# A change to a kernel

A Trainium2 kernel in raw Bass for eight cores. Each change is traced through the code before it is run; then its result is given, and at the end why.

## The inputs

From the reference program:

~~~python
D_MODEL = 1024
BATCH = 1
SEQ = 1024
DEPTH = 1
CHUNK = 64
PLE_DIM = 256
RET_HEADS = 4
RET_QK_DIM = 64
RET_V_DIM = 128
RET_ROT_BASE = 10000.0
ATT_Q_HEADS = 8
ATT_KV_HEADS = 2
ATT_HEAD_DIM = 64
WINDOW = 128
WINDOW_CHUNKS = WINDOW // CHUNK
ROPE_THETA = 500000.0
ROPE_DIM = ATT_HEAD_DIM // 4
D_FF = 2816
CONV_WIDTH = 3
LN_EPS = 1e-5
RMS_EPS = 1e-6
NEG_INF = -1e30
ALPHA = (2.0 * DEPTH) ** 0.25
BETA = (8.0 * DEPTH) ** -0.25
RET_Q_W = RET_HEADS * RET_QK_DIM
RET_V_W = RET_HEADS * RET_V_DIM
ATT_Q_W = ATT_Q_HEADS * ATT_HEAD_DIM
ATT_KV_W = ATT_KV_HEADS * ATT_HEAD_DIM
IN_WIDTHS = (RET_Q_W, RET_Q_W, RET_V_W, RET_V_W, ATT_Q_W, ATT_KV_W, ATT_KV_W)
IN_SCALES = (1.0, 1.0, BETA, 1.0, 1.0, 1.0, BETA)
IN_SPLITS = tuple(int(s) for s in np.cumsum(IN_WIDTHS)[:-1])
IN_COLS = sum(IN_WIDTHS)
MIX_WIDTH = RET_V_W + ATT_Q_W
kernel_name = "hybrid_retention_swa_sink_layer"
_drawn_inputs = setup_inputs
def setup_inputs(seed: int = 0) -> dict:
    key = jax.random.key(seed)
    ks = jax.random.split(key, 16)
    def nrm(k, shape, scale):
        return jax.random.normal(k, shape, jnp.float32) * scale
    x = nrm(ks[0], (BATCH, SEQ, D_MODEL), 1.0)
    p = nrm(ks[1], (DEPTH, BATCH, SEQ, PLE_DIM), 1.0)
    positions = (jax.random.randint(ks[2], (BATCH, 1), 0, 4096, jnp.int32)
                 + jnp.arange(SEQ, dtype=jnp.int32)[None, :])
    col_scale = jnp.concatenate([jnp.full((w,), s, jnp.float32) for w, s in zip(IN_WIDTHS, IN_SCALES)])
    w_in = nrm(ks[3], (DEPTH, D_MODEL, IN_COLS), D_MODEL ** -0.5) * col_scale
    w_out = nrm(ks[4], (DEPTH, MIX_WIDTH, D_MODEL), MIX_WIDTH ** -0.5 * BETA)
    attn_sinks = nrm(ks[5], (DEPTH, ATT_Q_HEADS), 0.5)
    ln1_g = 1.0 + nrm(ks[6], (DEPTH, D_MODEL), 0.02)
    ln1_b = nrm(ks[7], (DEPTH, D_MODEL), 0.02)
    w_up = nrm(ks[8], (DEPTH, D_MODEL, 2 * D_FF), D_MODEL ** -0.5)
    conv_w = nrm(ks[9], (DEPTH, CONV_WIDTH, 2 * D_FF), CONV_WIDTH ** -0.5)
    conv_b = nrm(ks[10], (DEPTH, 2 * D_FF), 0.02)
    w_down = nrm(ks[11], (DEPTH, D_FF, D_MODEL), D_FF ** -0.5 * BETA)
    ln2_g = 1.0 + nrm(ks[12], (DEPTH, D_MODEL), 0.02)
    ln2_b = nrm(ks[13], (DEPTH, D_MODEL), 0.02)
    w_ple_gate = nrm(ks[14], (DEPTH, D_MODEL, D_MODEL), D_MODEL ** -0.5)
    w_ple_proj = nrm(ks[15], (DEPTH, PLE_DIM, D_MODEL), PLE_DIM ** -0.5)
    return {"x": x, "p": p, "positions": positions, "w_in": w_in, "w_out": w_out,
            "attn_sinks": attn_sinks, "ln1_g": ln1_g, "ln1_b": ln1_b, "w_up": w_up,
            "conv_w": conv_w, "conv_b": conv_b, "w_down": w_down, "ln2_g": ln2_g,
            "ln2_b": ln2_b, "w_ple_gate": w_ple_gate, "w_ple_proj": w_ple_proj}
def setup_inputs(seed=0):
    import zlib
    import numpy as np
    out = dict(_drawn_inputs(seed))
    spreads = {}
    factors = {'attn_sinks': 8.0,
     'ln1_g': 2.9,
     'ln1_b': 3.079,
     'conv_b': 7.234,
     'ln2_g': 3.214,
     'ln2_b': 3.055}
    for name, (base, spread) in spreads.items():
        noise = np.random.default_rng([zlib.crc32(name.encode()), seed]).standard_normal(out[name].shape)
        drawn = base * np.exp(spread * noise) if base else spread * noise
        out[name] = __import__('jax').numpy.asarray(drawn.astype(out[name].dtype))
    for name, factor in factors.items():
        out[name] = (out[name] * factor).astype(out[name].dtype)
    return out
~~~

## The kernel

This version passes the check below. Parts that the changes do not touch are left out, as marked.

~~~python
import itertools
import numpy as np
import concourse.bass as bass
from concourse import mybir
from contextlib import ExitStack
P = 128
CORES = 8
TOKENS = 1024
MODEL = 1024
NK = MODEL // P
CHUNK = 64
RET_HEADS, RET_QK, RET_V = 4, 64, 128
PAIRS = RET_HEADS // 2
Q_HEADS, KV_HEADS, HEAD = 8, 2, 64
GROUP = Q_HEADS // KV_HEADS
FF = 2816
NF = FF // P
ROPE_DIM = HEAD // 4
HALF_R, HALF_A = RET_QK // 2, ROPE_DIM // 2
ALPHA = 2.0 ** 0.25
LN_EPS, RMS_EPS = 1e-5, 1e-6
HALO = 2
QW = P + HALO
WIN = 2 * P
Q0 = WIN - QW
PRE_T = TOKENS // P - 2
W = 512
MASKED = -1e30
WARM_UP = 8
ANGLE_MAGIC = 1.5 * 2.0 ** 23
TWO_PI = (6.28125, 1.9340515136718750e-3, 1.2551362e-6)
PI_BELOW = 3.1415925
A_PERM_R, A_PERM_A = 0, P
A_FREQ_R, A_FREQ_A = 2 * P, 2 * P + 1
A_FREQ_PRE = 2 * P + 2
A_END = A_FREQ_PRE + HALF_R
B_QDEC = 0
B_KDEC = B_QDEC + PAIRS * QW
B_KDEC_PRE = B_KDEC + RET_HEADS
B_SDEC = B_KDEC_PRE + PRE_T * RET_HEADS
B_IDENT = B_SDEC + PAIRS
B_DECAY = B_IDENT + P
B_DECAY_H = B_DECAY + RET_HEADS * P
B_END = B_DECAY_H + RET_HEADS * HALO
C_PREV_MASK, C_HALO_KEEP = 0, 1
S_SINK, S_SINK_H, S_LN1 = 2, 6, 8
S_END = S_LN1 + 2 * NK
UNIT = 2048
SLOTS = 14
PREVIOUS = ["xT0", "xT1", "xT2", "x0", "x1", "x2"]
OTHERS = ["xw", "rk_hi", "x0_hi", "x1_hi", "x2_hi", "kx"]
GATES = 4
UNITS = ["rk", "xw", "rk_hi", "akv", "rq", "aq0", "aq1", "rg0", "rg1", "rv0", "rv1", "xT0", "xT1", "xT2", "x0", "x0_hi",
         "x1", "x1_hi", "x2", "x2_hi", "ple", "kx", "out0", "out1", "out2", "out3"]
LEAD = ["rk", "akv"]
LEAD_CUTS = {"rk": (0, 1, 2, 4, 6, NK), "xw": (0, 1, 2, 4, 6, NK), "akv": (0, 2, 4, 6, NK)}
SLOT = {"akv": 0, "rq": 1, "aq0": 2, "aq1": 3, "rg0": 4, "rg1": 5, "xT0": 6, "xT1": 7, "rk": 8, "rv0": 9, "rv1": 10,
        "rk_hi": 11, "xw": 12, "xT2": 13, "x0": 0, "x1": 1, "x2": 2, "x0_hi": 3, "x1_hi": 4, "x2_hi": 5, "kx": 6, "ple": 7,
        "out0": 8, "out1": 11, "out2": 13, "out3": 3}
TURNS = [4, 5, 1, 2, 0, 6, 9, 10, 8, 11]
GATE_HI = [12, 7, 13, 3]
# ... lines 62 to 64 left out
GATE_PARTS = 4
GATE_FROM = 4
# ... lines 67 to 74 left out
SHARED = [u for u in UNITS if u not in PREVIOUS + OTHERS + LEAD]
def build(nc, lead, xw, x_units, w_units, cst_a_in, cst_q_in, cst_b_in, small_in, pos_in, conv_in, ln2, pT_in, out):
    fp32, f32r = mybir.dt.float32, mybir.dt.float32r
    ALU, ACT, AX = mybir.AluOpType, mybir.ActivationFunctionType, mybir.AxisListType
    ctx = ExitStack()
    with ctx:
        offsets = {}
        place = {"next": nc.sbuf_base + (-nc.sbuf_base) % 64}
        def sb(name, shape, dt=fp32):
            t = nc.alloc_sbuf_tensor_at(name, [P] + list(shape), dt, offset=place["next"])
            offsets[t.name] = place["next"]
            size = 4 * int(np.prod(shape))
            place["next"] += size + (-size) % 32
            assert place["next"] <= nc.sbuf_top, name
            return t
        def over(name, first, shape, dt=fp32):
            return nc.alloc_sbuf_tensor_at(name, [P] + list(shape), dt, offset=offsets[first.name])
        def sem(name):
            return ctx.enter_context(nc.semaphore(name))
# ... lines 94 to 97 left out
        cst_a, cst_b = sb("cst_a", [A_END]), sb("cst_b", [B_END])
        small = sb("small", [S_END])
        conv = sb("conv", [NF, 8])
        ones_rms, ones_ln, alpha_ident = sb("ones_rms", [P]), sb("ones_ln", [P]), sb("alpha_ident", [P])
        minus_half, eps_rms, eps_ln = sb("minus_half", [1]), sb("eps_rms", [1]), sb("eps_ln", [1])
# ... lines 103 to 112 left out
        N_TRIG = 2 * WIN + PRE_T * HALF_R
# ... lines 114 to 116 left out
        rk_raw, rq_raw, aq_raw, ak_raw = (sb("rk_raw", [PAIRS, WIN]), sb("rq_raw", [PAIRS, QW]),
                                          sb("aq_raw", [GROUP, QW]), sb("ak_raw", [WIN]))
# ... lines 119 to 135 left out
        probs, probs_h = sb("probs", [2, 4, P]), sb("probs_h", [KV_HEADS, P])
        probsT, probsT_h = sb("probsT", [2, 4, P]), sb("probsT_h", [KV_HEADS, GROUP * HALO])
        stat = sb("stat", [3, 6, 4])
        y_sq, y_normed, y_rstd = sb("y_sq", [2, 2 * QW]), sb("y_normed", [2, 2 * QW]), sb("y_rstd", [2, 2 * QW])
        k_tables = over("k_tables", y_sq, [2, PRE_T, RET_HEADS, HALF_R])
        assert offsets[y_sq.name] + 4 * 2 * PRE_T * RET_HEADS * HALF_R <= place["next"]
        cos_k, sin_k = k_tables[:, 0, :, :, :], k_tables[:, 1, :, :, :]
        place["end"], place["next"] = place["next"], first_half
        conv_ab, g_ff = sb("conv_ab", [2, 2, P]), sb("g_ff", [2, P])
        g_hi, g_lo = sb("g_hi", [4, P], f32r), sb("g_lo", [4, P], f32r)
        down_hi, down_lo = sb("down_hi", [3, MODEL], f32r), sb("down_lo", [3, MODEL], f32r)
        gains = sb("gains", [2, MODEL])
        bn, mean = sb("bn", [2, 6]), sb("mean", [2])
        var2, rstd2 = sb("var2", [1]), sb("rstd2", [1])
# ... lines 150 to 155 left out
        ident = cst_b[:, B_IDENT:B_DECAY]
# ... lines 157 to 165 left out
        trig_r = (cos[:, 0:WIN], sin[:, 0:WIN])
        trig_a = (cos[:, WIN:2 * WIN], sin[:, WIN:2 * WIN])
        trig_pre = tuple(t[:, 2 * WIN:N_TRIG].rearrange("p (t f) -> p t f", t=PRE_T) for t in (cos, sin))
        banks = [ctx.enter_context(nc.psum_tensor(f"bank{j}", [P, W], fp32)) for j in range(8)]
        def bank(j):
            return banks[j][:, :]
        U_BANK, D_BANK, T_BANK, GATE_BANK = ((6, 7), (0, 2)), (3, 1), (6, 7), (0, 2, 3)
        OUT_BANK, GROUPS = (0, 7, 6), (slice(0, 3), slice(3, 6), slice(6, NK))
        PIECES = (slice(0, W), slice(W, W + W // 2), slice(W + W // 2, 2 * W))
        def before(u):
            return next((v for v in reversed(UNITS[:UNITS.index(u)]) if SLOT[v] == SLOT[u]), None)
        landed = {u: sum(SLOT[v] == SLOT[u] and v not in OTHERS + LEAD for v in UNITS[:n + 1])
                  for n, u in enumerate(UNITS)}
        def unit(u, shape, buffer=slots):
            t = buffer[SLOT[u]][:, :]
            return t.rearrange("p (a b) -> p a b", a=shape[0]) if len(shape) == 2 else \
                t.rearrange("p (a b c) -> p a b c", a=shape[0], b=shape[1])
        unit_in = [sem(f"unit_in{j}") for j in range(SLOTS)]
        lead_in = {u: [sem(f"{u}_in{j}") for j in range(len(c) - 1)] for u, c in LEAD_CUTS.items()}
        cst_a_s, cst_q_s, cst_b_s, pos_s, small_s, conv_s, pT_s, gains_s = (
            sem(n) for n in ("cst_a", "cst_q", "cst_b", "pos", "small", "conv", "pT", "gains"))
        out_s = sem("out")
        filled = sem("filled")
        angle_s, sine_s = sem("angle"), sem("sine")
        proj_rk, proj_ak, proj_rq, proj_aq, proj_v, proj_rg = (
            sem("proj_" + n) for n in ("rk", "ak", "rq", "aq", "v", "rg"))
        raw_rk, raw_ak, raw_rq, raw_aq = (sem("raw_" + n) for n in ("rk", "ak", "rq", "aq"))
        swap_rk, swap_ak, swap_rq, swap_aq = (sem("swap_" + n) for n in ("rk", "ak", "rq", "aq"))
        rot_rk, rot_ak, rot_rq, rot_aq = (sem("rot_" + n) for n in ("rk", "ak", "rq", "aq"))
        v_s, v_even_s, silu_s = sem("v"), sem("v_even"), sem("silu")
        rk_hi_s, rk_lo_s, xT_lo_s, x_lo_s, x_hi_s = (
            sem(n) for n in ("rk_hi", "rk_lo", "xT_lo", "x_lo", "x_hi"))
        pre_proj, pre_read, pre_rot, k_hi_s, k_lo_s = (sem(n) for n in ("pre_proj", "pre_read", "pre_rot", "k_hi", "k_lo"))
        kprev_T, kprev_s = sem("kprev_T"), sem("kprev")
        r_score, r_decayed = sem("r_score"), sem("r_decayed")
# ... lines 201 to 217 left out
        FILLS = 8
        GATE_TASKS = GATES * GATE_PARTS
        def gate_part(q):
            return q // GATE_PARTS, slice(q % GATE_PARTS * (UNIT // GATE_PARTS),
                                          (q % GATE_PARTS + 1) * (UNIT // GATE_PARTS))
        def wait_unit(engine, u):
            engine.wait_ge(unit_in[SLOT[u]], 16 * landed[u])
        def lead_tile(u, j):
            a, b = LEAD_CUTS[u][j:j + 2]
            return slots[SLOT[u]][:, a * WIN:b * WIN]
        def lead_part(u, j):
            a, b = LEAD_CUTS[u][j:j + 2]
            flat, at = (xw, 0) if u == "xw" else (lead, LEAD.index(u) * P * UNIT)
            return flat[at + a * P * WIN:at + b * P * WIN].rearrange("(p c) -> p c", p=P)
        def last_use(u):
            kind = u.rstrip("0123456789")
            j = int(u[len(kind):] or 0)
            return {"rk": (pre_proj, PRE_T), "rk_hi": (pre_proj, PRE_T), "xw": (l_x, 1),
                    "akv": (proj_v, 1), "rq": (proj_rq, 1), "aq": (proj_aq, j + 1), "rg": (proj_rg, j + 1),
                    "rv": (st_done, 1), "kx": (st_done, 1),
                    "xT": (pre_proj, 2 * j + 2),
                    "x": (kx_done, NK), "x0_hi": (kx_done, NK), "x1_hi": (kx_done, NK), "x2_hi": (kx_done, NK),
                    "out": (o_done, (1, 2, 2, 3)[j % 4]), "ple": (ple_done, 1),
                    "up": (u_done, 2 * j + 2), "down": (down_lo_s, 2 * j + 2)}[kind]
        block = ctx.enter_context(nc.Block())
        @block.sync
        def _(sp):
            def load(u):
                if before(u):
                    sp.wait_ge(*last_use(before(u)))
                src = x_units[PREVIOUS.index(u)] if u in PREVIOUS else w_units[SHARED.index(u)]
                sp.dma_start(slots[SLOT[u]][:, :], src).then_inc(unit_in[SLOT[u]], 16)
            for j in range(len(LEAD_CUTS["rk"]) - 1):
                sp.dma_start(lead_tile("rk", j), lead_part("rk", j)).then_inc(lead_in["rk"][j], 16)
                if j == 1:
                    sp.dma_start(posi[:, :], pos_in).then_inc(pos_s, 16)
                if j == 2:
                    sp.dma_start(cst_a[:, :], cst_a_in).then_inc(cst_a_s, 16)
            for j in (0, 2):
                sp.dma_start(lead_tile("akv", j), lead_part("akv", j)).then_inc(lead_in["akv"][j], 16)
            load("rq")
            sp.dma_start(cst_b[:, 0:B_IDENT], cst_q_in).then_inc(cst_q_s, 16)
            for u in ("aq0", "aq1", "rg0", "rg1"):
                load(u)
            sp.dma_start(small[:, :], small_in).then_inc(small_s, 16)
            sp.dma_start(cst_b[:, B_IDENT:B_END], cst_b_in).then_inc(cst_b_s, 16)
            for u in UNITS[UNITS.index("rv0"):UNITS.index("ple")]:
                if u not in OTHERS:
                    load(u)
            sp.dma_start(pT[:, :, :], pT_in).then_inc(pT_s, 16)
            sp.dma_start(conv[:, :, :], conv_in).then_inc(conv_s, 16)
            load("ple")
            for u in UNITS[UNITS.index("out0"):]:
                if u == f"up{NF // 2}":
                    sp.wait_ge(l_mean, 1)
                    sp.dma_start(gains[:, :, :], ln2).then_inc(gains_s, 16)
                load(u)
            for n, cols in enumerate(PIECES):
                sp.wait_ge(gt_add, n + 1)
                sp.dma_start(out[:, cols], o[:, cols]).then_inc(out_s, 16)
            sp.wait_ge(out_s, 16 * len(PIECES))
        @block.tensor
        def _(pe):
            mm = nc.tensor.matmul
            def three(dst, a_hi, a_lo, b_hi, b_lo, first, last):
                mm(dst, a_hi, b_hi, start=first, stop=False)
                mm(dst, a_hi, b_lo, start=False, stop=False)
                return mm(dst, a_lo, b_hi, start=False, stop=last)
            def columns(dst, w, x):
                for k in range(NK):
                    last = mm(dst, w(k), x(k), start=k == 0, stop=k == NK - 1)
                return last
            def tokens(dst, x, w):
                for k in range(NK):
                    last = mm(dst, x(k), w(k), start=k == 0, stop=k == NK - 1)
                return last
            def window(k):
                return xT[:, k, :]
            def queries(k):
                return xT[:, k, Q0:WIN]
            pe.wait_ge(filled, 1)
            for _ in range(WARM_UP):
                mm(bank(6)[:, 0:P], ones_rms[:, :], ones_rms[:, :], start=True, stop=True)
            def lead_piece(u, k):
                if k in LEAD_CUTS[u]:
                    pe.wait_ge(lead_in[u][LEAD_CUTS[u].index(k)], 16)
            rk_w, akv_w = unit("rk", (NK, 256)), unit("akv", (NK, 256))
            RK_BANK = (0, 7)
# ... lines 306 to 313 left out
            for k in range(NK):
# ... lines 315 to 318 left out
                for b in range(2):
                    last = mm(bank(2)[:, b * P:(b + 1) * P], xT[:, k, b * P:(b + 1) * P], akv_w[:, k, P:2 * P],
                              start=k == 0 and b == 0, stop=k == NK - 1 and b == 1, skip_group_check=True)
            last.then_inc(proj_v, 1)
            def project(u, dst, done, between=None):
                wait_unit(pe, u)
                w = unit(u, (NK, 256))
                for n in range(2):
                    last = columns(dst[:, n * QW:(n + 1) * QW], lambda k: w[:, k, n * P:(n + 1) * P], queries)
                    if n == 0 and between is not None:
                        between()
                last.then_inc(done, 1)
            pe.wait_ge(cst_a_s, 16)
            perm_r, perm_a = cst_a[:, A_PERM_R:A_PERM_A], cst_a[:, A_PERM_A:A_FREQ_R]
            pe.wait_ge(raw_rk, 2)
            mm(bank(3), perm_r, rk_raw[:, :, :].rearrange("p n t -> p (n t)"), start=True, stop=True)\
                .then_inc(swap_rk, 1)
            def swap_k():
                pe.wait_ge(raw_ak, 1)
                mm(bank(5)[:, 0:WIN], perm_a, ak_raw[:, :], start=True, stop=True).then_inc(swap_ak, 1)
            def swap_r():
                pe.wait_ge(raw_rq, 1)
                mm(bank(0)[:, 0:2 * QW], perm_r, rq_raw[:, :, :].rearrange("p n t -> p (n t)"), start=True,
                   stop=True).then_inc(swap_rq, 1)
            def swap_q(j):
                pe.wait_ge(raw_aq, j + 1)
                mm(bank((1, 4)[j])[:, 0:2 * QW], perm_a, aq_raw[:, 2 * j:2 * j + 2, :].rearrange("p n t -> p (n t)"),
                   start=True, stop=True).then_inc(swap_aq, 1)
            project("rq", bank(4), proj_rq, swap_k)
            project("aq0", bank(6), proj_aq, swap_r)
            project("aq1", bank(7), proj_aq, lambda: swap_q(0))
            pe.wait_ge(rot_ak, 1)
            project("rg0", bank(5), proj_rg, lambda: swap_q(1))
            project("rg1", bank(6), proj_rg)
            def att_scores():
                pe.wait_ge(rot_rq, 1)
                pe.wait_ge(rot_aq, 2)
                pe.wait_ge(v_s, 1)
                for e in range(2):
                    dst = bank(1 + e).rearrange("p (c g k) -> p c g k", c=2, g=KV_HEADS)
                    runs = [(0, P, CHUNK), (CHUNK, CHUNK, CHUNK)] if e == 0 else [(0, P, P)]
                    for cp in range(2):
                        for at, key, size in runs:
                            last = mm(dst[:, cp, :, at:at + size],
                                      aqT[:, e, 2 * cp:2 * cp + 2, :].rearrange("p c i -> p (c i)"),
                                      akT[:, :, key:key + size], start=True, stop=True)
                    last.then_inc(a_score, 1)
                mm(bank(0)[0:GROUP * HALO, 0:2 * P].rearrange("p (g k) -> p g k", g=KV_HEADS),
                   aqT_h[:, :, :].rearrange("p c i -> p (c i)"), akT[:, :, 0:P], start=True, stop=True)\
                    .then_inc(a_score, 1)
            rv_w = [unit(f"rv{p}", (NK, 256)) for p in range(PAIRS)]
            for b in range(2):
                pe.wait_ge(rot_rk, 1) if b == 0 else pe.wait_ge(rot_aq, 2)
                for p in range(PAIRS):
                    wait_unit(pe, f"rv{p}")
# ... lines 374 to 378 left out
                last.then_inc(proj_v, 1)
            def transpose(dst, src, rows=P):
                return nc.tensor.transpose(dst, src, ident[0:rows, 0:rows])
            pe.wait_ge(cst_b_s, 16)
# ... lines 383 to 392 left out
            PRE_BANK = (7, 0)
            for t in range(PRE_T):
                if t == 0:
                    pe.wait_ge(raw_aq, 2)
                    pe.wait_ge(rk_lo_s, 1)
                elif t == 1:
# ... lines 399 to 460 left out
            def retention_out(h):
                return bank(1 + h // 2)[:, (h % 2) * QW:(h % 2 + 1) * QW]
            def values_of(block, h):
                return rv[:, block, h * RET_V:(h + 1) * RET_V]
# ... lines 465 to 480 left out
            OUT_TILES = [range(g.start, g.stop) for g in GROUPS]
            def out_part(n, heads, first, last):
                for k in heads:
                    for m in OUT_TILES[n]:
                        w = unit(f"out{m // 2}", (NK, 256))
                        i = m - OUT_TILES[n][0]
                        ins = mm(bank(OUT_BANK[n])[:, i * QW:(i + 1) * QW], w[:, k, (m % 2) * P:(m % 2 + 1) * P],
                                 mixT[:, k, :], start=first and k == heads[0] and i == 0,
                                 stop=last and k == heads[-1] and m == OUT_TILES[n][-1], skip_group_check=True)
                return ins
# ... lines 491 to 505 left out
            out_part(1, range(4, 5), True, False)
            pe.wait_ge(filled, FILLS)
            for p in range(PAIRS):
                pe.wait_ge(r_sq, p + 1)
                mm(bank(3 + 2 * p)[:, 0:2 * QW], ones_rms[:, :], y_sq[:, p, :], start=True, stop=True).then_inc(r_ms, 1)
            out_part(1, range(5, NK), False, False)
            wait_unit(pe, "out3")
            out_part(2, range(4, NK), True, False)
            mean_dst = bank(4)[:, 0:QW]
            def mean_part(heads, last):
                for k in heads:
                    ins = mm(mean_dst, w_mean[:, k, :], mixT[:, k, :], start=False, stop=last and k == heads[-1])
                return ins
# ... lines 519 to 525 left out
            pe.wait_ge(r_mix, 2)
            mean_part(range(2, 4), True).then_inc(l_mean, 1)
            for n in range(3):
                out_part(n, range(2, 4), False, True).then_inc(o_done, 1)
            for n in range(3):
                pe.wait_ge(l_sq, n + 1)
# ... lines 532 to 556 left out
            def down(f):
                pe.wait_ge(down_lo_s, f + 1)
                pe.wait_ge(g_hi_s, f + 1)
                def high(half):
                    cols = slice(half * W, (half + 1) * W)
                    mm(bank(D_BANK[half]), g_hi[:, f % 4, :], down_hi[:, f % 3, cols], start=f == 0, stop=False)
                    mm(bank(D_BANK[half]), g_hi[:, f % 4, :], down_lo[:, f % 3, cols], start=False, stop=False)
                    if f == 0:
                        for k in range(4 * half, 4 * half + 4):
                            mm(bank(D_BANK[half])[:, (k % 4) * P:(k % 4 + 1) * P], hT[:, k, HALO:QW],
                               alpha_ident[:, :], start=False, stop=False)
                def low(half):
                    cols = slice(half * W, (half + 1) * W)
                    if half == 0:
                        pe.wait_ge(g_lo_s, f + 1)
                    return mm(bank(D_BANK[half]), g_lo[:, f % 4, :], down_hi[:, f % 3, cols], start=False,
                              stop=f == NF - 1)
# ... lines 574 to 618 left out
        def _(act):
            A = nc.scalar.activation
            steps = {"n": 0}
            def copy(dst, src):
                return A(dst, src, ACT.Copy)
            def split_hi(dst, u):
                act.wait_ge(unit_in[SLOT[u]], 16 * landed[u])
                return copy(dst, slots[SLOT[u]][:, :])
            for j in range(len(LEAD_CUTS["xw"]) - 1):
                act.dma_start(lead_tile("xw", j), lead_part("xw", j)).then_inc(lead_in["xw"][j], 16)
            for j in (1, 3):
                act.dma_start(lead_tile("akv", j), lead_part("akv", j)).then_inc(lead_in["akv"][j], 16)
            act.wait_ge(filled, 1)
            copy(newton[:, 0:P], ones_rms[:, :])
            for n in range(PAIRS):
                act.wait_ge(proj_rk, n + 1)
                copy(rk_raw[:, n, :], bank((0, 7)[n])[:, 0:WIN]).then_inc(raw_rk, 1)
            copy(rk_hi, slots[SLOT["rk"]][:, :]).then_inc(rk_hi_s, 1)
            act.wait_ge(angle_s, 1)
            A(sin[:, :], sin[:, :], ACT.Sin).then_inc(sine_s, 1)
            A(cos[:, :], cos[:, :], ACT.Sin, scale=0.5).then_inc(sine_s, 1)
            act.wait_ge(proj_ak, 1)
            copy(ak_raw[:, :], bank(1)[:, 0:WIN]).then_inc(raw_ak, 1)
            act.wait_ge(proj_v, 1)
            copy(av[:, :, :].rearrange("p b e -> p (b e)"), bank(2)[:, 0:256]).then_inc(v_s, 1)
            act.wait_ge(proj_rq, 1)
            copy(rq_raw[:, :, :].rearrange("p n t -> p (n t)"), bank(4)[:, 0:2 * QW]).then_inc(raw_rq, 1)
            for j in range(2):
                act.wait_ge(proj_aq, j + 1)
                copy(aq_raw[:, 2 * j:2 * j + 2, :].rearrange("p n t -> p (n t)"), bank(6 + j)[:, 0:2 * QW])\
                    .then_inc(raw_aq, 1)
            for j in range(PRE_T // 2):
                split_hi(tall_hi[f"xT{j}"], f"xT{j}").then_inc(x_hi_s, 1)
            def flat_split(j):
                act.wait_ge(*last_use(before(f"x{j}_hi")))
                split_hi(flat_hi[f"x{j}"], f"x{j}").then_inc(x_hi_s, 1)
            def exps(n, src, dst, rows, blocks):
                act.wait_ge(a_max, n + 1)
                for b in range(blocks):
                    A(dst[0:rows, b, :], src[0:rows, b * P:(b + 1) * P], ACT.Exp, bias=stat[0:rows, n, 1, b:b + 1],
                      scale=HEAD ** -0.5, accum_out=stat[0:rows, n, 2, b:b + 1])
                A(stat[0:rows, n, 4, 0:blocks], stat[0:rows, n, 3, 0:blocks], ACT.Exp).then_inc(a_exp, 1)
# ... lines 661 to 670 left out
            for j in range(2):
                act.wait_ge(proj_rg, j + 1)
                A(gate_r[:, 2 * j:2 * j + 2, :].rearrange("p n t -> p (n t)"), bank(5 + j)[:, 0:2 * QW], ACT.Silu)\
                    .then_inc(silu_s, 1)
# ... lines 675 to 683 left out
            for e in range(2):
                copy(mixT[:, 4:8, HALO + e * CHUNK:HALO + (e + 1) * CHUNK],
                     bank(4)[:, e * 256:(e + 1) * 256].rearrange("p (c i) -> p c i", c=GROUP))
            copy(mixT[:, 4:8, 0:HALO], bank(5)[:, 0:8].rearrange("p (c i) -> p c i", c=GROUP)).then_inc(a_mix, 1)
            def take_kx(k):
                act.wait_ge(kx_done, k + 1)
                copy(kx[:, k, :], bank((7, 0)[k % 2])[:, 0:256]).then_inc(kx_s, 1)
# ... lines 691 to 701 left out
            def rsqrt(y, v, eps):
                A(y, v, ACT.Ln, bias=eps).then_inc(act_s, 1)
                steps["n"] += 1
                act.wait_ge(act_s, steps["n"])
                return A(y, y, ACT.Exp, scale=-0.5)
            act.wait_ge(filled, FILLS)
            for p in range(PAIRS):
                act.wait_ge(r_ms, p + 1)
# ... lines 710 to 720 left out
            def down_split(f):
                if f % 2 == 0:
                    wait_unit(act, f"down{f // 2}")
                if f >= 3:
                    act.wait_ge(d_done, f - 2)
                copy(down_hi[:, f % 3, :], unit(f"down{f // 2}", (2, MODEL))[:, f % 2, :]).then_inc(down_hi_s, 1)
            def conv_first(f, part):
                act.wait_ge(u_done, 2 * f + part + 1)
                if f >= 2 and part == 0:
                    act.wait_ge(g_mul, f - 1)
                par = conv[:, f, part * 4:part * 4 + 4]
                A(conv_ab[:, f % 2, part, :], bank(U_BANK[f % 2][part])[:, HALO:QW], ACT.Identity,
                  scale=par[:, 2:3], bias=par[:, 3:4]).then_inc(c_init, 1)
            def gate_high(q):
                j, cols = gate_part(q)
                wait_unit(act, f"gate{j}")
                copy(gate_hi[j][:, cols], slots[SLOT[f"gate{j}"]][:, cols]).then_inc(gate_hi_s, 1)
# ... lines 738 to 747 left out
            act.wait_ge(n_rstd, 1)
            A(diag[:, :], ident, ACT.Identity, scale=rstd2[:, :]).then_inc(n_diag, 1)
            for half in range(2):
                act.wait_ge(n_T, half + 1)
# ... lines 752 to 757 left out
        def _(dve):
            V = nc.vector
            steps = {"n": 0}
            def own(ins):
                ins.then_inc(dve_s, 1)
                steps["n"] += 1
            def settle():
                dve.wait_ge(dve_s, steps["n"])
            def split_lo(dst, src, hi):
                return V.tensor_tensor(dst, src, hi.bitcast(fp32), ALU.subtract)
            def unit_lo(u, hi):
                return split_lo(parts[SLOT[u]][:, :], slots[SLOT[u]][:, :], hi)
            dve.wait_ge(pos_s, 16)
            dve.wait_ge(cst_a_s, 16)
            own(V.tensor_copy(pos[:, :], posi[:, :]))
            settle()
# ... lines 774 to 798 left out
            dve.wait_ge(rk_hi_s, 1)
            split_lo(rk_lo, slots[SLOT["rk"]][:, :], rk_hi).then_inc(rk_lo_s, 1)
            dve.wait_ge(sine_s, 2)
            own(V.tensor_tensor(cos[:, :], cos[:, :], cos[:, :], ALU.mult))
            settle()
            own(V.tensor_scalar(cos[:, :], cos[:, :], -2.0, 1.0, ALU.mult, ALU.add))
            settle()
            def rotate(raw, swapped, trig, toks, n, products_read=None):
                if products_read is not None:
                    dve.wait_ge(*products_read)
                width = toks.stop - toks.start
                c, s = (t[:, toks].unsqueeze(1).to_broadcast([P, n, width]) for t in trig)
                a, b = (t[:, 0:n * width].rearrange("p (n t) -> p n t", n=n) for t in (by_cos, by_sin))
                own(V.tensor_tensor(a, raw, c, ALU.mult))
                own(V.tensor_tensor(b, swapped.rearrange("p (n t) -> p n t", n=n), s, ALU.mult))
                settle()
                return a, b
            dve.wait_ge(raw_rk, 2)
            dve.wait_ge(swap_rk, 1)
            a, b = rotate(rk_raw[:, :, :], bank(3), trig_r, slice(0, WIN), PAIRS)
            V.tensor_tensor(rkT[:, :, :], a, b, ALU.add).then_inc(rot_rk, 1)
            dve.wait_ge(raw_ak, 1)
            dve.wait_ge(swap_ak, 1)
            dve.wait_ge(filled, FILLS)
            a, b = rotate(ak_raw[:, :].unsqueeze(1), bank(5)[:, 0:WIN], trig_a, slice(0, WIN), 1, (rot_rk, 1))
            for g in range(KV_HEADS):
                rows = slice(g * HEAD, (g + 1) * HEAD)
                last = V.tensor_tensor(akT[rows, g, :], a[rows, 0, :], b[rows, 0, :], ALU.add)
            last.then_inc(rot_ak, 1)
            dve.wait_ge(cst_q_s, 16)
            def tables(view, c):
                shape = [P, PRE_T, RET_HEADS, HALF_R]
                return V.tensor_tensor(view, c.unsqueeze(2).to_broadcast(shape),
                                       k_decay_pre.unsqueeze(3).to_broadcast(shape), ALU.mult)
            own(tables(cos_k, trig_pre[0]))
            own(tables(sin_k, trig_pre[1]))
            dve.wait_ge(raw_rq, 1)
            dve.wait_ge(swap_rq, 1)
            a, b = rotate(rq_raw[:, :, :], bank(0)[:, 0:2 * QW], trig_r, slice(Q0, WIN), PAIRS, (rot_ak, 1))
            own(V.tensor_tensor(rq_rot[:, :, :], a, b, ALU.add))
            settle()
            for s in range(2):
                rows = slice(s * RET_QK, (s + 1) * RET_QK)
                last = V.tensor_tensor(rqT[rows, :, s, :], rq_rot[rows, :, :], q_decay[rows, :, :], ALU.mult)
            last.then_inc(rot_rq, 1)
            for j in range(2):
                dve.wait_ge(raw_aq, j + 1)
                dve.wait_ge(swap_aq, j + 1)
                a, b = rotate(aq_raw[:, 2 * j:2 * j + 2, :], bank((1, 4)[j])[:, 0:2 * QW], trig_a, slice(Q0, WIN), 2,
                              (rot_aq, 1) if j else None)
                V.tensor_tensor(aqT_h[:, 2 * j:2 * j + 2, :], a[:, :, 0:HALO], b[:, :, 0:HALO], ALU.add)
                for e in range(2):
                    cols = slice(HALO + e * CHUNK, HALO + (e + 1) * CHUNK)
                    last = V.tensor_tensor(aqT[:, e, 2 * j:2 * j + 2, :], a[:, :, cols], b[:, :, cols], ALU.add)
                last.then_inc(rot_aq, 1)
            def tall_lo(j):
                dve.wait_ge(x_hi_s, j + 1)
                unit_lo(f"xT{j}", tall_hi[f"xT{j}"]).then_inc(xT_lo_s, 1)
            def flat_lo(j):
                dve.wait_ge(x_hi_s, PRE_T // 2 + j + 1)
                unit_lo(f"x{j}", flat_hi[f"x{j}"]).then_inc(x_lo_s, 1)
            tall_lo(0)
            tall_lo(1)
            def att_max(n, scores, snk, rows, blocks):
                s = scores[0:rows, :].rearrange("p (b k) -> p b k", k=P)
                top, neg, rest = (stat[0:rows, n, j, 0:blocks] for j in (0, 1, 3))
                own(V.reduce_max(top, s, AX.X))
                settle()
                own(V.scalar_tensor_tensor(out=top, in0=top, scalar=HEAD ** -0.5, in1=snk, op0=ALU.mult, op1=ALU.max))
                settle()
                own(V.tensor_tensor(rest, snk, top, ALU.subtract))
                settle()
                V.tensor_scalar(neg, top, -1.0, None, ALU.mult).then_inc(a_max, 1)
            def att_normalise(n, dst, rows, blocks):
                dve.wait_ge(a_exp, n + 1)
                total = stat[0:rows, n, 5, 0:blocks]
                own(V.tensor_tensor(total, stat[0:rows, n, 2, 0:blocks], stat[0:rows, n, 4, 0:blocks], ALU.add))
                settle()
                own(V.reciprocal(total, total))
                settle()
                V.tensor_tensor(dst, dst, total.unsqueeze(2).to_broadcast([rows, blocks, P]), ALU.mult)\
                    .then_inc(a_prob, 1)
# ... lines 881 to 897 left out
            def pre_lo(t):
                dve.wait_ge(k_hi_s, t + 1)
                split_lo(k_lo[:, t, :], k_pre[:, t, :], k_hi[:, t, :]).then_inc(k_lo_s, 1)
# ... lines 901 to 922 left out
            V.tensor_tensor(k_prev[:, :].rearrange("p (n d) -> p n d", n=RET_HEADS),
                            bank(3)[:, 0:256].rearrange("p (n d) -> p n d", n=RET_HEADS),
                            k_decay.unsqueeze(2).to_broadcast([P, RET_HEADS, RET_QK]), ALU.mult).then_inc(kprev_s, 1)
            dve.wait_ge(r_score, 1)
            V.tensor_tensor(score[:, :, :], bank(1).rearrange("p (h i) -> p h i", h=RET_HEADS), decayT, ALU.mult)\
# ... lines 928 to 931 left out
            def row_sums(j):
                wait_unit(dve, f"out{j}")
                own(V.reduce_sum(w_sums[:, j, :], unit(f"out{j}", (NK, 256)), AX.X))
# ... lines 935 to 953 left out
            def refine(y, v, eps, tmp):
                own(V.scalar_tensor_tensor(out=tmp, in0=y, scalar=-0.5, in1=y, op0=ALU.mult, op1=ALU.mult))
                settle()
                own(V.scalar_tensor_tensor(out=tmp, in0=v, scalar=eps, in1=tmp, op0=ALU.add, op1=ALU.mult))
                settle()
                own(V.scalar_tensor_tensor(out=y, in0=tmp, scalar=1.5, in1=y, op0=ALU.add, op1=ALU.mult))
                settle()
# ... lines 961 to 982 left out
            def by_tile(x):
                return x.unsqueeze(2).to_broadcast([P, NK, HALO])
# ... lines 985 to 1000 left out
            def down_rest(f):
                dve.wait_ge(down_hi_s, f + 1)
                split_lo(down_lo[:, f % 3, :], unit(f"down{f // 2}", (2, MODEL))[:, f % 2, :], down_hi[:, f % 3, :])\
                    .then_inc(down_lo_s, 1)
            def conv_taps(f, part):
                dve.wait_ge(c_init, 2 * f + part + 1)
                par = conv[:, f, part * 4:part * 4 + 4]
                c = conv_ab[:, f % 2, part, :]
                for back in (1, 2):
                    u = bank(U_BANK[f % 2][part])[:, HALO - back:QW - back]
                    last = V.scalar_tensor_tensor(out=c, in0=u, scalar=par[:, 2 - back:3 - back], in1=c, op0=ALU.mult,
                                                  op1=ALU.add)
                    if back == 1:
                        own(last)
                        settle()
                last.then_inc((c_a, c_done)[part], 1)
# ... lines 1017 to 1029 left out
            def gate_low(q):
                j, cols = gate_part(q)
                dve.wait_ge(gate_hi_s, q + 1)
                split_lo(parts[SLOT[f"gate{j}"]][:, cols], slots[SLOT[f"gate{j}"]][:, cols], gate_hi[j][:, cols])\
                    .then_inc(gate_lo_s, 1)
# ... lines 1035 to 1046 left out
            settle()
            V.tensor_scalar(var2[:, :], mean[:, 1:2], LN_EPS, None, ALU.add).then_inc(n_var, 1)
            dve.wait_ge(gains_s, 16)
            for half in range(2):
# ... lines 1051 to 1071 left out
        def _(pool):
            G = nc.gpsimd
            fills = [(ones_rms[:, :], 1.0 / RET_V), (akT[:, :, :], 0.0), (rqT[:, :, :, :], 0.0),
                     (ones_ln[:, :], 1.0 / MODEL), (minus_half[:, :], -0.5),
                     (eps_rms[:, :], RMS_EPS), (eps_ln[:, :], LN_EPS)]
            for dst, value in fills:
                G.memset(dst, value).then_inc(filled, 1)
            pool.wait_ge(cst_b_s, 16)
            G.tensor_scalar(alpha_ident[:, :], ident, ALPHA, None, ALU.mult).then_inc(filled, 1)
            pool.wait_ge(filled, FILLS)
            def split_lo(dst, src, hi):
                return G.tensor_tensor(dst, src, hi.bitcast(fp32), ALU.subtract)
            def unit_lo(u, hi):
                return split_lo(parts[SLOT[u]][:, :], slots[SLOT[u]][:, :], hi)
            pool.wait_ge(v_s, 1)
            G.tensor_copy(v_even[0:CHUNK, :], av[0:CHUNK, 1, :]).then_inc(v_even_s, 1)
            G.tensor_copy(v_even[CHUNK:P, :], av[CHUNK:P, 0, :]).then_inc(v_even_s, 1)
            pool.wait_ge(v_even_s, 2)
            pool.wait_ge(n_var, 1)
            G.tensor_tensor(rstd2[:, :], var2[:, :], minus_half[:, :], ALU.pow).then_inc(n_rstd, 1)
def constants():
    a = np.zeros((P, A_END), np.float64)
    d = np.arange(P) % RET_QK
    swap_r = np.arange(P) - d + (d + HALF_R) % RET_QK
    swap_a = np.arange(P) - d + np.where(d < ROPE_DIM, (d + HALF_A) % ROPE_DIM, d)
    a[swap_r, A_PERM_R + np.arange(P)] = 1.0
    a[swap_a, A_PERM_A + np.arange(P)] = 1.0
    ret = 10000.0 ** -(np.arange(HALF_R, dtype=np.float32) * np.float32(1 / (HALF_R - 1))).astype(np.float64)
    att = 500000.0 ** -(np.arange(HALF_A, dtype=np.float32) / HALF_A).astype(np.float64)
    a[:, A_FREQ_R] = np.where(d < HALF_R, -1.0, 1.0) * ret[d % HALF_R]
    a[:, A_FREQ_A] = np.where(d < ROPE_DIM, np.where(d < HALF_A, -1.0, 1.0) * att[d % HALF_A], 0.0)
    a[:, A_FREQ_PRE:A_END] = ret
    gamma = 1.0 - 2.0 ** (-5.0 - np.arange(RET_HEADS))
    scale = RET_QK ** -0.5
    b = np.zeros((P, B_END), np.float64)
    b[:, B_IDENT:B_DECAY] = np.eye(P)
    i, j = np.arange(P)[None, :], np.arange(P)[:, None]
    same, later = i // CHUNK == j // CHUNK, i // CHUNK > j // CHUNK
    in_query = np.concatenate([np.arange(P - HALO, P), np.arange(P)])
    to_state = PRE_T * P - 1.0 - np.arange(PRE_T * P).reshape(PRE_T, P).T
    for h, g in enumerate(gamma):
        decay = np.where(same, g ** np.abs(i - j), np.where(later, g ** np.maximum(i - j, 0), 0.0))
        decay = decay * g ** -(i + 1.0) * scale
        b[:, B_DECAY + h * P:B_DECAY + (h + 1) * P] = decay
        b[:, B_DECAY_H + h * HALO:B_DECAY_H + (h + 1) * HALO] = decay[:, P - HALO:P]
        p, s = divmod(h, 2)
        b[s * RET_QK:(s + 1) * RET_QK, B_QDEC + p * QW:B_QDEC + (p + 1) * QW] = g ** (in_query + 1.0)
        b[s * RET_QK:(s + 1) * RET_QK, B_SDEC + p] = g ** P
        b[:, B_KDEC + h] = g ** (P - 1.0 - np.arange(P)) * scale
        b[:, B_KDEC_PRE + h:B_SDEC:RET_HEADS] = g ** to_state * scale
    return a.astype(np.float32), b.astype(np.float32)
def kernel(x, p, positions, w_in, w_out, attn_sinks, ln1_g, ln1_b, w_up, conv_w, conv_b,
# ... lines 1124 to 1131 left out
    def by_partition(w):
        return w.reshape(-1, P, w.shape[1]).transpose(1, 0, 2).reshape(P, -1)
    heads = np.arange(Q_HEADS * HEAD).reshape(KV_HEADS, GROUP, HEAD).transpose(1, 0, 2).reshape(-1)
    aq = w_in[:, 1536 + heads]
# ... lines 1136 to 1146 left out
    def cut(w, u):
        return np.concatenate([w[:, i * WIN:j * WIN].reshape(-1) for i, j in itertools.pairwise(LEAD_CUTS[u])])
# ... lines 1149 to 1155 left out
    cst_a, cst_b = constants()
# ... lines 1157 to 1162 left out
    ln2 = a(np.tile(np.stack([np.asarray(t)[0] for t in (ln2_g, ln2_b)]), (P, 1, 1)))
# ... lines 1164 to 1167 left out
    for c in range(CORES):
        t0 = c * P
        before, window = x_all[t0:t0 + PRE_T * P], x_all[t0 + PRE_T * P:t0 + front + P]
# ... lines 1171 to 1174 left out
        in_maps.append({
# ... lines 1176 to 1178 left out
            "pos_in": a(np.concatenate([np.tile(pos_all[t0 + PRE_T * P:t0 + front + P], (P, 1)),
# ... lines 1180 to 1184 left out
    args = {n: nc.dram_tensor(n, t.shape, mybir.dt.from_np(t.dtype), kind="ExternalInput").ap()
            for n, t in in_maps[0].items()}
    args["out"] = nc.dram_tensor("out", (P, MODEL), mybir.dt.float32, kind="ExternalOutput").ap()
# ... lines 1188 to 1191 left out
~~~

## The check

Each version is built for the chip and then run in the instruction-level simulator with its race detector on. The run must end, and the outputs must be finite and agree with the reference within bounds. A version can fail by a data race, a semaphore race, a deadlock, NaN or inf, wrong values, a read of memory that it has not written, or a refusal by the build. The simulator fills memory that was never written with NaN and refuses most reads of bytes that still belong to an earlier tile.

## Change 1, to the kernel above

~~~diff
--- before.py
+++ after.py
@@ -30,9 +30,7 @@
 ANGLE_MAGIC = 1.5 * 2.0 ** 23
 TWO_PI = (6.28125, 1.9340515136718750e-3, 1.2551362e-6)
 PI_BELOW = 3.1415925
-A_PERM_R, A_PERM_A = 0, P
-A_FREQ_R, A_FREQ_A = 2 * P, 2 * P + 1
-A_FREQ_PRE = 2 * P + 2
+A_FREQ_R, A_FREQ_A, A_FREQ_PRE = 0, 1, 2
 A_END = A_FREQ_PRE + HALF_R
 B_QDEC = 0
 B_KDEC = B_QDEC + PAIRS * QW
@@ -140,6 +138,10 @@
         k_tables = over("k_tables", y_sq, [2, PRE_T, RET_HEADS, HALF_R])
         assert offsets[y_sq.name] + 4 * 2 * PRE_T * RET_HEADS * HALF_R <= place["next"]
         cos_k, sin_k = k_tables[:, 0, :, :, :], k_tables[:, 1, :, :, :]
+        swapped = over("swapped", probs, [2 * WIN + WIN + (PAIRS + GROUP) * QW])
+        rk_sw, ak_sw = swapped[:, 0:2 * WIN], swapped[:, 2 * WIN:3 * WIN]
+        rq_sw = swapped[:, 3 * WIN:3 * WIN + PAIRS * QW]
+        aq_sw = [swapped[:, 3 * WIN + (PAIRS + 2 * j) * QW:3 * WIN + (PAIRS + 2 * j + 2) * QW] for j in range(2)]
         place["end"], place["next"] = place["next"], first_half
         conv_ab, g_ff = sb("conv_ab", [2, 2, P]), sb("g_ff", [2, P])
         g_hi, g_lo = sb("g_hi", [4, P], f32r), sb("g_lo", [4, P], f32r)
@@ -185,7 +187,7 @@
         cst_a_s, cst_q_s, cst_b_s, pos_s, small_s, conv_s, pT_s, gains_s = (
             sem(n) for n in ("cst_a", "cst_q", "cst_b", "pos", "small", "conv", "pT", "gains"))
         out_s = sem("out")
-        filled = sem("filled")
+        filled, alpha_s = sem("filled"), sem("alpha")
         angle_s, sine_s = sem("angle"), sem("sine")
         proj_rk, proj_ak, proj_rq, proj_aq, proj_v, proj_rg = (
             sem("proj_" + n) for n in ("rk", "ak", "rq", "aq", "v", "rg"))
@@ -320,35 +322,18 @@
                     last = mm(bank(2)[:, b * P:(b + 1) * P], xT[:, k, b * P:(b + 1) * P], akv_w[:, k, P:2 * P],
                               start=k == 0 and b == 0, stop=k == NK - 1 and b == 1, skip_group_check=True)
             last.then_inc(proj_v, 1)
-            def project(u, dst, done, between=None):
+            def project(u, dst, done):
                 wait_unit(pe, u)
                 w = unit(u, (NK, 256))
                 for n in range(2):
                     last = columns(dst[:, n * QW:(n + 1) * QW], lambda k: w[:, k, n * P:(n + 1) * P], queries)
-                    if n == 0 and between is not None:
-                        between()
                 last.then_inc(done, 1)
-            pe.wait_ge(cst_a_s, 16)
-            perm_r, perm_a = cst_a[:, A_PERM_R:A_PERM_A], cst_a[:, A_PERM_A:A_FREQ_R]
+            project("rq", bank(4), proj_rq)
+            project("aq0", bank(6), proj_aq)
             pe.wait_ge(raw_rk, 2)
-            mm(bank(3), perm_r, rk_raw[:, :, :].rearrange("p n t -> p (n t)"), start=True, stop=True)\
-                .then_inc(swap_rk, 1)
-            def swap_k():
-                pe.wait_ge(raw_ak, 1)
-                mm(bank(5)[:, 0:WIN], perm_a, ak_raw[:, :], start=True, stop=True).then_inc(swap_ak, 1)
-            def swap_r():
-                pe.wait_ge(raw_rq, 1)
-                mm(bank(0)[:, 0:2 * QW], perm_r, rq_raw[:, :, :].rearrange("p n t -> p (n t)"), start=True,
-                   stop=True).then_inc(swap_rq, 1)
-            def swap_q(j):
-                pe.wait_ge(raw_aq, j + 1)
-                mm(bank((1, 4)[j])[:, 0:2 * QW], perm_a, aq_raw[:, 2 * j:2 * j + 2, :].rearrange("p n t -> p (n t)"),
-                   start=True, stop=True).then_inc(swap_aq, 1)
-            project("rq", bank(4), proj_rq, swap_k)
-            project("aq0", bank(6), proj_aq, swap_r)
-            project("aq1", bank(7), proj_aq, lambda: swap_q(0))
-            pe.wait_ge(rot_ak, 1)
-            project("rg0", bank(5), proj_rg, lambda: swap_q(1))
+            project("aq1", bank(7), proj_aq)
+            project("rg0", bank(5), proj_rg)
+            pe.wait_ge(raw_aq, 1)
             project("rg1", bank(6), proj_rg)
             def att_scores():
                 pe.wait_ge(rot_rq, 1)
@@ -562,6 +547,7 @@
                     mm(bank(D_BANK[half]), g_hi[:, f % 4, :], down_hi[:, f % 3, cols], start=f == 0, stop=False)
                     mm(bank(D_BANK[half]), g_hi[:, f % 4, :], down_lo[:, f % 3, cols], start=False, stop=False)
                     if f == 0:
+                        pe.wait_ge(alpha_s, 1)
                         for k in range(4 * half, 4 * half + 4):
                             mm(bank(D_BANK[half])[:, (k % 4) * P:(k % 4 + 1) * P], hT[:, k, HALO:QW],
                                alpha_ident[:, :], start=False, stop=False)
@@ -630,23 +616,37 @@
                 act.dma_start(lead_tile("akv", j), lead_part("akv", j)).then_inc(lead_in["akv"][j], 16)
             act.wait_ge(filled, 1)
             copy(newton[:, 0:P], ones_rms[:, :])
+            def swap(dst, src, done, half, heads):
+                for at in heads:
+                    for a, b in ((at, at + half), (at + half, at)):
+                        act.dma_start(dst[a:a + half, :], src[b:b + half, :]).then_inc(done, 16)
+            BLOCKS = (0, RET_QK)
             for n in range(PAIRS):
                 act.wait_ge(proj_rk, n + 1)
                 copy(rk_raw[:, n, :], bank((0, 7)[n])[:, 0:WIN]).then_inc(raw_rk, 1)
+            act.wait_ge(raw_rk, 2)
+            act.wait_ge(filled, FILLS)
+            swap(rk_sw, rk_raw[:, :, :].rearrange("p n t -> p (n t)"), swap_rk, HALF_R, BLOCKS)
             copy(rk_hi, slots[SLOT["rk"]][:, :]).then_inc(rk_hi_s, 1)
             act.wait_ge(angle_s, 1)
             A(sin[:, :], sin[:, :], ACT.Sin).then_inc(sine_s, 1)
             A(cos[:, :], cos[:, :], ACT.Sin, scale=0.5).then_inc(sine_s, 1)
             act.wait_ge(proj_ak, 1)
             copy(ak_raw[:, :], bank(1)[:, 0:WIN]).then_inc(raw_ak, 1)
+            act.wait_ge(raw_ak, 1)
+            swap(ak_sw, ak_raw[:, :], swap_ak, HALF_A, BLOCKS)
             act.wait_ge(proj_v, 1)
             copy(av[:, :, :].rearrange("p b e -> p (b e)"), bank(2)[:, 0:256]).then_inc(v_s, 1)
             act.wait_ge(proj_rq, 1)
             copy(rq_raw[:, :, :].rearrange("p n t -> p (n t)"), bank(4)[:, 0:2 * QW]).then_inc(raw_rq, 1)
+            act.wait_ge(raw_rq, 1)
+            swap(rq_sw, rq_raw[:, :, :].rearrange("p n t -> p (n t)"), swap_rq, HALF_R, BLOCKS)
             for j in range(2):
                 act.wait_ge(proj_aq, j + 1)
                 copy(aq_raw[:, 2 * j:2 * j + 2, :].rearrange("p n t -> p (n t)"), bank(6 + j)[:, 0:2 * QW])\
                     .then_inc(raw_aq, 1)
+                act.wait_ge(raw_aq, j + 1)
+                swap(aq_sw[j], aq_raw[:, 2 * j:2 * j + 2, :].rearrange("p n t -> p (n t)"), swap_aq, HALF_A, BLOCKS)
             for j in range(PRE_T // 2):
                 split_hi(tall_hi[f"xT{j}"], f"xT{j}").then_inc(x_hi_s, 1)
             def flat_split(j):
@@ -814,13 +814,13 @@
                 settle()
                 return a, b
             dve.wait_ge(raw_rk, 2)
-            dve.wait_ge(swap_rk, 1)
-            a, b = rotate(rk_raw[:, :, :], bank(3), trig_r, slice(0, WIN), PAIRS)
+            dve.wait_ge(swap_rk, 64)
+            a, b = rotate(rk_raw[:, :, :], rk_sw, trig_r, slice(0, WIN), PAIRS)
             V.tensor_tensor(rkT[:, :, :], a, b, ALU.add).then_inc(rot_rk, 1)
             dve.wait_ge(raw_ak, 1)
-            dve.wait_ge(swap_ak, 1)
+            dve.wait_ge(swap_ak, 64)
             dve.wait_ge(filled, FILLS)
-            a, b = rotate(ak_raw[:, :].unsqueeze(1), bank(5)[:, 0:WIN], trig_a, slice(0, WIN), 1, (rot_rk, 1))
+            a, b = rotate(ak_raw[:, :].unsqueeze(1), ak_sw, trig_a, slice(0, WIN), 1, (rot_rk, 1))
             for g in range(KV_HEADS):
                 rows = slice(g * HEAD, (g + 1) * HEAD)
                 last = V.tensor_tensor(akT[rows, g, :], a[rows, 0, :], b[rows, 0, :], ALU.add)
@@ -833,8 +833,8 @@
             own(tables(cos_k, trig_pre[0]))
             own(tables(sin_k, trig_pre[1]))
             dve.wait_ge(raw_rq, 1)
-            dve.wait_ge(swap_rq, 1)
-            a, b = rotate(rq_raw[:, :, :], bank(0)[:, 0:2 * QW], trig_r, slice(Q0, WIN), PAIRS, (rot_ak, 1))
+            dve.wait_ge(swap_rq, 64)
+            a, b = rotate(rq_raw[:, :, :], rq_sw, trig_r, slice(Q0, WIN), PAIRS, (rot_ak, 1))
             own(V.tensor_tensor(rq_rot[:, :, :], a, b, ALU.add))
             settle()
             for s in range(2):
@@ -843,8 +843,8 @@
             last.then_inc(rot_rq, 1)
             for j in range(2):
                 dve.wait_ge(raw_aq, j + 1)
-                dve.wait_ge(swap_aq, j + 1)
-                a, b = rotate(aq_raw[:, 2 * j:2 * j + 2, :], bank((1, 4)[j])[:, 0:2 * QW], trig_a, slice(Q0, WIN), 2,
+                dve.wait_ge(swap_aq, 64 * (j + 1))
+                a, b = rotate(aq_raw[:, 2 * j:2 * j + 2, :], aq_sw[j], trig_a, slice(Q0, WIN), 2,
                               (rot_aq, 1) if j else None)
                 V.tensor_tensor(aqT_h[:, 2 * j:2 * j + 2, :], a[:, :, 0:HALO], b[:, :, 0:HALO], ALU.add)
                 for e in range(2):
@@ -1072,13 +1072,14 @@
         def _(pool):
             G = nc.gpsimd
             fills = [(ones_rms[:, :], 1.0 / RET_V), (akT[:, :, :], 0.0), (rqT[:, :, :, :], 0.0),
-                     (ones_ln[:, :], 1.0 / MODEL), (minus_half[:, :], -0.5),
+                     (swapped[:, :], 0.0), (ones_ln[:, :], 1.0 / MODEL), (minus_half[:, :], -0.5),
                      (eps_rms[:, :], RMS_EPS), (eps_ln[:, :], LN_EPS)]
             for dst, value in fills:
                 G.memset(dst, value).then_inc(filled, 1)
+            pool.wait_ge(filled, FILLS)
             pool.wait_ge(cst_b_s, 16)
-            G.tensor_scalar(alpha_ident[:, :], ident, ALPHA, None, ALU.mult).then_inc(filled, 1)
-            pool.wait_ge(filled, FILLS)
+            G.tensor_scalar(alpha_ident[:, :], ident, ALPHA, None, ALU.mult).then_inc(alpha_s, 1)
+            pool.wait_ge(alpha_s, 1)
             def split_lo(dst, src, hi):
                 return G.tensor_tensor(dst, src, hi.bitcast(fp32), ALU.subtract)
             def unit_lo(u, hi):
@@ -1092,10 +1093,6 @@
 def constants():
     a = np.zeros((P, A_END), np.float64)
     d = np.arange(P) % RET_QK
-    swap_r = np.arange(P) - d + (d + HALF_R) % RET_QK
-    swap_a = np.arange(P) - d + np.where(d < ROPE_DIM, (d + HALF_A) % ROPE_DIM, d)
-    a[swap_r, A_PERM_R + np.arange(P)] = 1.0
-    a[swap_a, A_PERM_A + np.arange(P)] = 1.0
     ret = 10000.0 ** -(np.arange(HALF_R, dtype=np.float32) * np.float32(1 / (HALF_R - 1))).astype(np.float64)
     att = 500000.0 ** -(np.arange(HALF_A, dtype=np.float32) / HALF_A).astype(np.float64)
     a[:, A_FREQ_R] = np.where(d < HALF_R, -1.0, 1.0) * ret[d % HALF_R]
~~~

### Trace

1. The diff, hunk by hunk.
 - Constants: the permutation columns leave `cst_a`, so the frequency columns become 0, 1 and 2, and `A_END` = 34.
 - New `swapped` laid over `probs`, with views `rk_sw`, `ak_sw`, `rq_sw`, `aq_sw[0..1]`.
 - New semaphore `alpha_s`.
 - PE: the `cst_a_s` wait, the four kinds of swap matmul and their waits go. Projections are reordered around `raw_rk` ≥ 2, and `rg1` waits for `raw_aq` ≥ 1. Banks 4 to 7 are touched.
 - PE `down`: a wait on `alpha_s` at f = 0.
 - ACT: `swap` issues four DMAs per call, on `swap_rk`, `swap_ak`, `swap_rq`, and twice on `swap_aq`.
 - DVE: `rotate` reads SBUF views instead of banks, with waits of 64, and `64 * (j + 1)` for aq.
 - Pool: a memset of `swapped` is added, and the alpha multiply increments `alpha_s`.
 - `constants()`: the permutation matrices go.

2. Does `swapped` fit? The widths are 512 + 256 + 6·130 = 1548 floats, or 6192 bytes. `probs` is 4096 bytes, `probs_h` 1024 and `probsT` 4096, consecutive, in all 9216. `swapped` therefore ends inside `probsT` and reaches neither `stat` nor `y_sq`, so it is clear of `k_tables`. The views are [0:512], [512:768], [768:1028], [1028:1288] and [1288:1548]: disjoint and in bounds.

3. Can the attention overwrite `swapped` too early? `exps` writes `probs` after `a_max`. DVE raises `a_max` after its rotations in program order, and the scores wait for `rot_aq` ≥ 2. The final adds depend on products already settled by `settle()`, and those products are the last reads of `swapped`. The writing of `probsT` belongs to attention work that consumes `probs`; part of that code is left out. No printed line writes there early.

4. Are all bytes written before they are read? `BLOCKS` is (0, 64). With `HALF_R` = 32, `swap` copies rows 32:64 to 0:32, 0:32 to 32:64, 96:128 to 64:96 and 64:96 to 96:128, which covers all rows. With `HALF_A` = 8 it covers 0:16 and 64:80. The other rows hold the memset's zero and meet a sine whose frequency is 0 for d ≥ 16, so their product is zero, as wanted. ACT issues the first swap after `act.wait_ge(filled, FILLS)`. The fills list now has eight memsets: `ones_rms`, `akT`, `rqT`, `swapped`, `ones_ln`, `minus_half`, `eps_rms`, `eps_ln`. `FILLS = 8` matches, so the memset is ordered before the DMAs.

5. Do the DMAs read finished sources? `act.wait_ge(raw_rk, 2)`, `raw_ak` ≥ 1, `raw_rq` ≥ 1 and `raw_aq` ≥ j + 1 each stand between the ACT copy and its DMA. These waits cover ACT's own writes. SBUF to SBUF from the ACT queue with an fp32 copy on both sides is a plain DMA and legal.

6. Do the PSUM banks still have owners in order? `rq` goes to bank 4 and `aq0` to bank 6, which earlier held only warm-up results on PE. `aq1` goes to bank 7, read as the second `rk` half; `pe.wait_ge(raw_rk, 2)` precedes it. `rg0` goes to bank 5, no longer used by a swap. `rg1` reuses bank 6 after `raw_aq` ≥ 1, which ACT raises after its copy from bank 6. Scores in banks 1 and 2 follow `rot_aq` and `v_s`, and bank 0 is covered by `raw_rk`. The bank choice of the later `rv` projection is left out, but its printed waits `rot_rk` and `rot_aq` remain.

7. Could the queues block one another? ACT needs `proj_rk`, the Pool fills, `angle_s`, `proj_ak`, `proj_v`, `proj_rq`, `proj_aq`. PE meanwhile needs `raw_rk` ≥ 2 before `aq1`, and ACT reaches that without `proj_aq`. `rg1` needs `raw_aq` ≥ 1, raised after `proj_aq` ≥ 1, which comes two projections earlier. DVE waits for DMAs that ACT issues in the same order as DVE consumes them. No cycle appears.

8. Alpha: Pool writes `alpha_ident` after `cst_b_s`, then increments `alpha_s`; PE waits for `alpha_s` ≥ 1 before its matmuls at f = 0. `filled` no longer includes alpha, and the printed reader has its own wait. This closes.

9. Are the DMA semaphore counts exact? `swap_rk`, `swap_ak` and `swap_rq` each receive four increments of 16, and DVE waits for 64, the full total. Whatever order the four finish in, 64 means all have landed. `out_s`, by comparison, is also waited on only at its total.

10. `swap_aq` differs. Trip j = 0 on ACT: wait `proj_aq` ≥ 1, copy, `raw_aq` ≥ 1, then four DMAs into `aq_sw[0]`, worth 64. Trip j = 1: wait `proj_aq` ≥ 2, copy, `raw_aq` ≥ 2, then four DMAs into `aq_sw[1]` on the same semaphore, to a total of 128. DVE's first wait is `dve.wait_ge(swap_aq, 64 * (j + 1))`, 64 at j = 0. Must the first batch have landed before the second is issued?

11. The second batch is gated by `proj_aq` ≥ 2 and `raw_aq` ≥ 2. PE raises `proj_aq` after `project("aq1", ...)`, whose waits are `raw_rk` and the unit's load. ACT raises `raw_aq` itself. None of these waits on `swap_aq`, and DVE's use of the first batch (`rot_aq`) gates neither ACT nor `aq1`. Eight DMAs can therefore be in flight on one semaphore.

12. Does the shared ACT queue give order? The Trainium skill's page on DMA bandwidth and descriptors says completion is not FIFO per issuing engine, and warns that two DMAs in flight sharing a semaphore let a wait pass on the later one's early increments. It asks for one semaphore per in-flight slot. Here HWDGE on 8 partitions gives k = 8 at most, so the sequencer adds the other 8 of the 16 at once. Three DMAs of the first batch landed (48), the fourth with only its immediate 8 (56), and one from the second batch with its immediate 8 gives 64. The wait at j = 0 passes with rows of `aq_sw[0]` still unwritten by their DMA. Different increments can meet that wait.

13. Remaining places: DVE's two SBUF inputs both start at partition 0, so the quadrants agree. `cst_a` shrinks with its producer; its omitted slices go by the same names. Neither adds a fault.

14. Weighing: space, fills, banks and the three single-batch semaphores hold. The fault is `swap_aq`, where the wait for 64 is not tied to the first four DMAs. Its consequence is an unordered read of `aq_sw[0]`, but the root, which a race detector is likely to name first, is the ambiguous wait. The forecast is a semaphore race.

Verdict before the run: it fails with a semaphore race (chance of passing: 9 in 100).

### Result

The version failed with a semaphore race.

~~~text
SemaphoreRace: DVE (I-2229) waits for semaphore $154 swap_aq >= 64, which can be met by Activation (I-1779) (incremented it to 16), Activation (I-1780) (incremented it to 32), Activation (I-1781) (incremented it to 48), Activation (I-1782) (incremented it to 64) and also by Activation (I-1786) (incremented it to 80), Activation (I-1787) (incremented it to 96), Activation (I-1788) (incremented it to 112), Activation (I-1789) (incremented it to 128): on hardware the wait may pass after either.
~~~

## Trying a fix

Steps 10 to 12 found it. DVE I-2229 waits for `swap_aq` at 64; Activation I-1779 to I-1782 are the j = 0 batch, I-1786 to I-1789 the j = 1 batch. Each batch needs its own semaphore, which adds no wait to ACT's queue.

~~~diff
--- before.py
+++ after.py
@@ -193,5 +193,6 @@
             sem("proj_" + n) for n in ("rk", "ak", "rq", "aq", "v", "rg"))
         raw_rk, raw_ak, raw_rq, raw_aq = (sem("raw_" + n) for n in ("rk", "ak", "rq", "aq"))
-        swap_rk, swap_ak, swap_rq, swap_aq = (sem("swap_" + n) for n in ("rk", "ak", "rq", "aq"))
+        swap_rk, swap_ak, swap_rq = (sem("swap_" + n) for n in ("rk", "ak", "rq"))
+        swap_aq = [sem(f"swap_aq{j}") for j in range(2)]
         rot_rk, rot_ak, rot_rq, rot_aq = (sem("rot_" + n) for n in ("rk", "ak", "rq", "aq"))
         v_s, v_even_s, silu_s = sem("v"), sem("v_even"), sem("silu")
@@ -647,5 +648,5 @@
                     .then_inc(raw_aq, 1)
                 act.wait_ge(raw_aq, j + 1)
-                swap(aq_sw[j], aq_raw[:, 2 * j:2 * j + 2, :].rearrange("p n t -> p (n t)"), swap_aq, HALF_A, BLOCKS)
+                swap(aq_sw[j], aq_raw[:, 2 * j:2 * j + 2, :].rearrange("p n t -> p (n t)"), swap_aq[j], HALF_A, BLOCKS)
             for j in range(PRE_T // 2):
                 split_hi(tall_hi[f"xT{j}"], f"xT{j}").then_inc(x_hi_s, 1)
@@ -844,5 +845,5 @@
             for j in range(2):
                 dve.wait_ge(raw_aq, j + 1)
-                dve.wait_ge(swap_aq, 64 * (j + 1))
+                dve.wait_ge(swap_aq[j], 64)
                 a, b = rotate(aq_raw[:, 2 * j:2 * j + 2, :], aq_sw[j], trig_a, slice(Q0, WIN), 2,
                               (rot_aq, 1) if j else None)
~~~

Each of the two semaphores gains exactly four increments of 16, so a wait for 64 can be met only by the batch that fills `aq_sw[j]`. The patch costs one more semaphore; the message's $154 leaves room below the limit of 256 unless left-out lines take many. The chief risk is a fault hidden behind the first, likely in left-out bank owners or in the overlays over `probs`; the printed orders there hold. Chance of passing: 85 in 100.

The patched version passed the check.

The run confirms the separate semaphores in the simulator; the patched version was not run on a chip. The patch cures the fault, keeps both batches in flight and gives up one more semaphore. "Each batch needs its own semaphore" is too strong: ACT waiting for `swap_aq` ≥ 64 before the second batch would also settle the wait, at the cost of that overlap. The forecast's doubts about banks and overlays rested on left-out lines. No other printed swap semaphore serves two batches.

## Why change 1 failed

An intermediate wait that counts DMA increments is sound only if later increments on its semaphore are ordered after the wait, or after the increments that it counted. DMAs in flight together give neither: the Trainium skill's DMA page says that completions are not FIFO per issuing engine. A chip could be harmed: DVE could read rows of `aq_sw[0]` still holding the memset's zero (not run). Before the change, two PE matmuls raised the semaphore, and they complete in program order.

The trace in hindsight. Steps 10 to 12 decided it; the arithmetic 48 + 8 + 8 = 64 holds for 8 partitions, k = 8. Step 7's "two projections earlier" holds only as a count of the two projections, aq1 and rg0, between the end of aq0 and the wait before rg1; aq0 itself is the third before rg1. The absence of a cycle stands. No second fault was named. The patched version settles in the simulator the doubts over the overlay on `probs`, the eight fills, the bank order and the deadlock question; the chip is not thereby cleared. Steps 3 and 6 rested partly on left-out lines, and said so.

To carry over. When a swap by matmul becomes a batch of DMAs, check every semaphore that two batches share: an intermediate wait such as 64 of 128 is safe only if the second batch's increments are ordered after that wait or after the first batch's increments, for example by waiting for the first batch before issuing the second.
